# A change to a kernel

A Trainium2 kernel in Tile for eight cores. Each change is traced through the code before it is run; then its result is given, and at the end why.

## The inputs

From the reference program:

~~~python
D_MODEL = 1024
BATCH = 1
SEQ = 1024
DEPTH = 1
N_MEM = 256
DN_HEADS = 4
DN_HEAD_DIM = 128
DN_CONV = 4
DN_CHUNK = 64
SA_HEADS = 4
SA_HEAD_DIM = 64
SA_KV_RANK = 128
IDX_HEADS = 8
IDX_DIM = 64
IDX_TOPK_MAX = 256
QBLOCK = 128
MEM_HEADS = 4
MEM_HEAD_DIM = 64
DN_WIDTH = DN_HEADS * DN_HEAD_DIM
SA_WIDTH = SA_HEADS * SA_HEAD_DIM
MEM_WIDTH = MEM_HEADS * MEM_HEAD_DIM
MIX_WIDTH = DN_WIDTH + SA_WIDTH + MEM_WIDTH
IN_SPLITS = (
    DN_WIDTH, DN_WIDTH, DN_WIDTH, DN_WIDTH, DN_HEADS, DN_HEADS,
    SA_WIDTH, SA_KV_RANK, SA_WIDTH, IDX_HEADS * IDX_DIM, IDX_DIM, IDX_HEADS,
    MEM_WIDTH, MEM_WIDTH,
)
IN_WIDTH = sum(IN_SPLITS)
DEEPNORM_ALPHA = (2.0 * DEPTH) ** 0.25
DEEPNORM_BETA = (8.0 * DEPTH) ** -0.25
LN_EPS = 1e-5
RMS_EPS = 1e-6
kernel_name = 'hybrid_deltanet_dsa_memory_deepnorm'
_drawn_inputs = setup_float32
def setup_float32(seed: int = 0) -> dict:
    key = jax.random.key(0)
    ks = jax.random.split(key, 14)
    nrm = jax.random.normal
    x = nrm(ks[0], (BATCH, SEQ, D_MODEL), jnp.float32)
    mem = nrm(ks[1], (BATCH, N_MEM, D_MODEL), jnp.float32)
    w_in = nrm(ks[2], (DEPTH, D_MODEL, IN_WIDTH), jnp.float32) * D_MODEL ** -0.5
    v0 = 2 * DN_WIDTH
    w_in = w_in.at[:, :, v0:v0 + DN_WIDTH].multiply(DEEPNORM_BETA)
    conv_w = nrm(ks[3], (DEPTH, DN_CONV, 3 * DN_WIDTH), jnp.float32) * DN_CONV ** -0.5
    dn_a_log = jnp.log(jax.random.uniform(ks[4], (DEPTH, DN_HEADS), jnp.float32, 1.0, 16.0))
    dt = jnp.exp(jax.random.uniform(ks[5], (DEPTH, DN_HEADS), jnp.float32,
                                    float(np.log(1e-3)), float(np.log(1e-1))))
    dn_dt_bias = dt + jnp.log(-jnp.expm1(-dt))
    dn_norm_w = 1.0 + 0.02 * nrm(ks[6], (DEPTH, DN_HEAD_DIM), jnp.float32)
    kv_norm_w = 1.0 + 0.02 * nrm(ks[7], (DEPTH, SA_KV_RANK), jnp.float32)
    w_uk = nrm(ks[8], (DEPTH, SA_HEADS, SA_KV_RANK, SA_HEAD_DIM), jnp.float32) * SA_KV_RANK ** -0.5
    w_uv = nrm(ks[9], (DEPTH, SA_HEADS, SA_KV_RANK, SA_HEAD_DIM), jnp.float32) * (SA_KV_RANK ** -0.5 * DEEPNORM_BETA)
    w_mem_kv = nrm(ks[10], (DEPTH, D_MODEL, 2 * MEM_WIDTH), jnp.float32) * D_MODEL ** -0.5
    w_mem_kv = w_mem_kv.at[:, :, MEM_WIDTH:].multiply(DEEPNORM_BETA)
    w_out = nrm(ks[11], (DEPTH, MIX_WIDTH, D_MODEL), jnp.float32) * (MIX_WIDTH ** -0.5 * DEEPNORM_BETA)
    ln_g = 1.0 + 0.02 * nrm(ks[12], (DEPTH, D_MODEL), jnp.float32)
    ln_b = 0.02 * nrm(ks[13], (DEPTH, D_MODEL), jnp.float32)
    return {'x': x, 'mem': mem, 'w_in': w_in, 'conv_w': conv_w, 'dn_a_log': dn_a_log,
            'dn_dt_bias': dn_dt_bias, 'dn_norm_w': dn_norm_w, 'kv_norm_w': kv_norm_w,
            'w_uk': w_uk, 'w_uv': w_uv, 'w_mem_kv': w_mem_kv, 'w_out': w_out,
            'ln_g': ln_g, 'ln_b': ln_b}
def setup_float32(seed=0):
    import zlib
    import numpy as np
    out = dict(_drawn_inputs(seed))
    spreads = {}
    factors = {'mem': 6.608,
     'dn_a_log': 2.915,
     'dn_norm_w': 59.472,
     'kv_norm_w': 26.665,
     'w_uk': 2.796,
     'w_mem_kv': 5.886,
     'ln_g': 8.359,
     'ln_b': 7.939}
    for name, (base, spread) in spreads.items():
        noise = np.random.default_rng([zlib.crc32(name.encode()), seed]).standard_normal(out[name].shape)
        drawn = base * np.exp(spread * noise) if base else spread * noise
        out[name] = __import__('jax').numpy.asarray(drawn.astype(out[name].dtype))
    for name, factor in factors.items():
        out[name] = (out[name] * factor).astype(out[name].dtype)
    return out
def setup_inputs():
    return {k: jnp.asarray(v).astype(jnp.bfloat16) for k, v in setup_float32(0).items()}
~~~

## The kernel

This version passes the check below. Parts that the changes do not touch are left out, as marked.

~~~python
import math
import ml_dtypes
import numpy as np
import concourse.bass as bass
from concourse import mybir
from concourse.libnrt import PhysicalAddress, get_dma_mask_from_physical, logical_to_physical_core_id
F32 = mybir.dt.float32
BF = mybir.dt.bfloat16
FP16 = mybir.dt.float16
A = mybir.AluOpType
AF = mybir.ActivationFunctionType
AX = mybir.AxisListType
GROUPS = [list(range(8))]
ALPHA = 2.0 ** 0.25
NIT = 11
BIS_MID = 3.0
SHIFT = 2.0 ** -10
COARSE = range(1, 9)
def input_shard_spec():
    return {}
def _consts():
    i = np.arange(128)
# ... lines 23 to 30 left out
    cb = np.concatenate([ident, ones] + masks, 1).astype(ml_dtypes.bfloat16)
    maskT = np.where(i[None, :] >= i[:, None], 0.0, -1e30).astype(np.float32)
    cols = np.zeros((128, 16), np.float32)
    cols[:, 0] = 4e-6
# ... lines 35 to 40 left out
    cols[:, 5] = BIS_MID - SHIFT
    cols[:, 8:16] = np.arange(1, 9)[None]
    cf = np.concatenate([maskT, (i[None, :] >= i[:, None]).astype(np.float32), cols], 1).astype(np.float32)
    key = np.arange(1024)
    r, rem = key // 128, key % 128
# ... lines 46 to 49 left out
    k2[1, 0:1024] = kpos % 8
    k2[:, 1024:] = np.repeat(slopes, 128)[None]
    cm = np.zeros((8, 128, 1024), np.float32)
    for p in range(8):
        q = np.arange(128)
        t = (q // 64) * 512 + p * 64 + q % 64
        cm[p] = np.where(kpos[None, :] > t[:, None], -1e4, BIS_MID)
    pc = np.zeros((8, 128, 4), np.float32)
    for p in range(8):
# ... lines 59 to 61 left out
def kernel(tc, ins, outs):
    nc = tc.nc
    V, S, G, T = nc.vector, nc.scalar, nc.gpsimd, nc.tensor
# ... lines 65 to 76 left out
    def mm(tile, out_ap, lhsT, rhs, start=True, stop=True):
        ins_ = T.matmul(out_ap, lhsT=lhsT, rhs=rhs, start=start, stop=stop)
        _chain(tile, ins_)
        return ins_
    def tr(tile, out_ap, in_ap, ident):
        ins_ = T.transpose(out_ap, in_ap, ident)
        _chain(tile, ins_)
        return ins_
    NOSYNC = mybir.DependencyInfo(mybir.DependencyClass.NoSync, mybir.DependencyReason.DATA)
    SYNC = mybir.DependencyInfo(mybir.DependencyClass.Sync, mybir.DependencyReason.DATA)
    def after(a, b, kind=NOSYNC):
        tc.add_manual_dep(a.ins, b.ins.name, kind, reason="order")
    phase = {"pre": None, "members": []}
    def new_phase(name):
        pre = S.preload_act_table_set(name)
        for m in phase["members"]:
            after(pre, m)
        phase["pre"], phase["members"] = pre, []
    def act(out_ap, in_ap, func, **kw):
        ins_ = S.activation(out_ap, in_ap, func, **kw)
        if func in (AF.Ln, AF.Tanh):
            after(ins_, phase["pre"])
            phase["members"].append(ins_)
        return ins_
    def _chain(tile, ins_):
        prev = last.get(id(tile))
        if prev is not None:
            tc.add_manual_dep(
                ins_.ins, prev[1].ins.name,
                mybir.DependencyInfo(mybir.DependencyClass.NoSync, mybir.DependencyReason.DATA),
                reason="order in bank",
            )
        last[id(tile)] = (tile, ins_)
    with tc.sbuf_pool(name="sb", bufs=1) as sb, tc.psum_pool(name="pp", bufs=1) as pp:
        def st(shape, dt, name):
            return sb.tile(shape, dt, name=name)
        def ps(dt=F32, cols=None):
            cols = cols or (512 if dt == F32 else 1024)
            return pp.tile([128, cols], dt, name="ps", tag="ps", bufs=3)
        def qs(dt=F32):
            return pp.tile([128, 512 if dt == F32 else 1024], dt, name="qs", tag="qs", bufs=1)
        def big():
            return pp.tile([128, 1024], F32, name="big", tag="big", bufs=1)
# ... lines 120 to 125 left out
        xh = sb.tile([128, 4, 1024], BF, name="xh", tag="B8a", bufs=1)
# ... lines 127 to 133 left out
        wqi = sb.tile([128, 8, 512], BF, name="wqi", tag="B8b", bufs=1)
        nc.sync.dma_start(wqi[:], win[:, :, 2696:3208])
        mem = sb.tile([128, 2, 1024], BF, name="mem", tag="B4m", bufs=1)
# ... lines 137 to 145 left out
        hsc = st([128, 4], BF, "hsc")
        nc.sync.dma_start(hsc[:, 0:1], ins["dn_dt_bias"][0:1, bass.ds(h, 1)].to_broadcast([128, 1]))
        nc.sync.dma_start(hsc[:, 1:2], ins["dn_a_log"][0:1, bass.ds(h, 1)].to_broadcast([128, 1]))
        nc.sync.dma_start(hsc[:, 2:3], ins["dn_norm_w"].rearrange("o d -> d o"))
        nc.sync.dma_start(cf[:], d_cf[:])
        kvw = st([128, 128], BF, "kvw")
        nc.sync.dma_start(kvw[:], ins["kv_norm_w"][0:1, :].to_broadcast([128, 128]))
        ident = cb[:, 0:128]
        ones = cb[:, 128:256]
# ... lines 155 to 158 left out
        halfc = pc[:, 0:1]
        ident16 = st([128, 128], FP16, "ident16")
        V.tensor_copy(ident16[:], ident)
        qiT = [st([128, 4, 128], FP16, "qiT%d" % e) for e in range(2)]
        for e in range(2):
# ... lines 164 to 168 left out
        with tc.manual_schedule(engines={mybir.EngineType.PE, mybir.EngineType.DVE, mybir.EngineType.Activation}):
# ... lines 170 to 182 left out
            with tc.collective(replica_groups=GROUPS, shared_outs=[allk[:]], sems=1, stream="ag1") as cc:
                cc.remote_dma_broadcast_einops(allk[:], payk[:], remote_sem=cc.sems[0], repeat="R p f -> S p R f")
                tick = st([128, 1], F32, "tick")
                i_tick = G.memset(tick[:], 0.0)
                after(i_tick, i_payk, SYNC)
                cc.wait_inc(cc.sems[0], 16, acquire=[allk[:]])
            wcol = st([128, 8], F32, "wcol")
# ... lines 190 to 194 left out
            for j in range(8):
                V.tensor_scalar(dgs[:, j, :], ident16[:], wcol[:, j : j + 1], None, op0=A.mult)
            for u in range(2):
                p = ps()
# ... lines 199 to 204 left out
            memT = sb.tile([128, 8, 256], BF, name="memT", tag="B4c", bufs=1)
            def mem_t(t):
                p = qs(BF)
                for kt in range(8):
                    tr(p, p[:, kt * 128 : kt * 128 + 128], mem[:, t, kt * 128 : kt * 128 + 128], ident)
                V.tensor_copy(memT[:, :, t * 128 : t * 128 + 128], p[:].rearrange("p (a b) -> p a b", a=8))
            late = []
            def ld(out_ap, in_ap):
                i_ = nc.sync.dma_start(out_ap, in_ap)
                late.append(i_)
                after(i_, i_tick, SYNC)
                if len(late) > 1:
                    after(i_, late[-2])
            ld(xh[:, 2:4, :], xhv[:, 2:4, :])
            ld(xhalo[:], x[0, bass.ds(half * 509, 3), :])
            wdn = sb.tile([128, 8, 4, 128], BF, name="wdn", tag="B8c", bufs=1)
            def load_wdn(b):
                ld(wdn[:, :, b, :], w_in[0][:, bass.ds(h * 128 + 512 * b, 128)].rearrange("(kt p) n -> p kt n", p=128))
# ... lines 223 to 227 left out
            cmk = sb.tile([128, 1024], BF, name="cmk", tag="B2c", bufs=1)
# ... lines 229 to 250 left out
            wom = sb.tile([128, 4, 1024], BF, name="wom", tag="B8a", bufs=1)
            ld(wom[64:128, :, :], ins["w_out"][0, 768:1024, :].rearrange("(kt p) n -> p kt n", p=64))
            xTh = [sb.tile([128, 4, 512], BF, name="xT%d" % e, tag="B4x%d" % e, bufs=1) for e in range(2)]
            def xt(kt, sl=slice(0, 512)):
                return xTh[kt // 4][:, kt % 4, sl]
            xhT = st([128, 8, 4], BF, "xhT")
            wb2 = st([128, 8, 2], BF, "wb2")
            def x_part(t):
                for e in range(2):
                    p = ps(BF)
                    for kt in range(4):
                        tr(p, p[:, kt * 128 : kt * 128 + 128], xh[:, t, (4 * e + kt) * 128 : (4 * e + kt) * 128 + 128], ident)
                    (S.copy if e else V.tensor_copy)(xTh[e][:, :, t * 128 : t * 128 + 128], p[:, 0:512].rearrange("p (a b) -> p a b", a=4))
            def x_halo():
                p = ps(BF)
                for kt in range(8):
                    tr(p, p[:, kt * 4 : kt * 4 + 3], xhalo[:, kt * 128 : kt * 128 + 128], ident[0:3, 0:3])
                V.tensor_copy(xhT[:, :, 0:3], p[:, 0:32].rearrange("p (a b) -> p a b", a=8)[:, :, 0:3])
# ... lines 269 to 271 left out
            def gate_mm():
                gp = gt["p"] = ps()
                for n in range(4):
                    for kt in range(8):
                        mm(gp, gp[:, 2 * n : 2 * n + 2], xt(kt, slice(n * 128, n * 128 + 128)), wb2[:, kt, :], kt == 0, kt == 7)
                graw = gt["raw"] = st([128, 4, 2], F32, "graw")
                S.copy(graw[:], gp[:, 0:8].rearrange("p (a b) -> p a b", a=4))
# ... lines 279 to 283 left out
            def gate_tanh():
                act(g4[:, 0, :], gt["raw"][:, :, 0:1].rearrange("p a o -> p (a o)"), AF.Tanh, scale=0.5)
                G.tensor_scalar(btok[:], g4[:, 0, :], 1.0, 0.5, op0=A.add, op1=A.mult)
            beta = st([128, 512], BF, "beta")
            def gate_beta():
                p = ps()
                for n in range(4):
                    mm(p, p[:, n * 128 : n * 128 + 128], btok[:, n : n + 1].to_broadcast([128, 128]), ident)
                S.copy(beta[:], p[:])
            ga = g4[:, 5, :]
            def hs_prep():
                V.tensor_copy(hs[:, 0:3], hsc[:, 0:3])
                act(nA[:], hs[:, 1:2], AF.Exp)
                V.tensor_scalar(nwh[:], hs[:, 2:3], 0.5, None, op0=A.mult)
            def gate_soft():
                araw = gt["raw"][:, :, 1:2].rearrange("p a o -> p (a o)")
                act(g4[:, 1, :], araw, AF.Abs, bias=hs[:, 0:1])
                act(g4[:, 2, :], g4[:, 1, :], AF.Exp, scale=-1.0)
                act(g4[:, 3, :], g4[:, 2, :], AF.Ln, bias=col(2))
                G.tensor_scalar(g4[:, 4, :], araw, hs[:, 0:1], 0.0, op0=A.add, op1=A.max)
                G.tensor_tensor(g4[:, 4, :], g4[:, 4, :], g4[:, 3, :], op=A.add)
                G.tensor_scalar(ga, g4[:, 4, :], nA[:], -1.0, op0=A.mult, op1=A.mult)
            gcol = st([128, 4], F32, "gcol")
            E = st([128, 512], BF, "E")
# ... lines 308 to 311 left out
            def gate_cum():
                pcum = ps()
                mm(pcum, pcum[:, 0:4], triu, ga)
                S.copy(gcol[:], pcum[:, 0:4])
                grep = gt["rep"] = ps()
                for n in range(4):
                    mm(grep, grep[:, n * 128 : n * 128 + 128], g4[:, 5, n : n + 1].to_broadcast([128, 128]), triu)
            def gate_dec():
                grep = gt["rep"]
                dif = sb.tile([128, 512], F32, name="dif", tag="T2", bufs=6)
# ... lines 322 to 325 left out
                V.tensor_copy(glast[:], grep[:].rearrange("p (n t) -> p n t", n=4)[:, :, 127:128].rearrange("p n o -> p (n o)"))
                act(E[:], dif[:], AF.Exp)
                act(eg[:], grep[:], AF.Exp)
                act(gl[:], glast[:], AF.Exp)
                G.tensor_tensor(gd0[:], glast[:], gcol[:], op=A.subtract)
                act(gdec[:], gd0[:], AF.Exp)
            cd = st([128, 12, 128], BF, "cd")
            G.tensor_tensor(
                cd[:], ident.unsqueeze(1).to_broadcast([128, 12, 128]),
                cw[:].rearrange("p a b -> p (a b)").unsqueeze(2).to_broadcast([128, 12, 128]), op=A.mult)
            hp = st([128, 3, 516], BF, "hp")
            x2 = {}
            kqp = {}
            def kq_proj(b, part=None):
                if part in (None, 0):
                    kqp[b] = ps()
                p = kqp[b]
                for kt in range(8) if part is None else range(4 * part, 4 * part + 4):
                    mm(p, p[:], wdn[:, kt, b, :], xt(kt), kt == 0, kt == 7)
                if part in (None, 1):
                    S.copy(hp[:, b, 3:515], p[:])
            def kq_halo(bs, ring=ps):
                p = ring()
                for b in bs:
                    for kt in range(8):
                        mm(p, p[:, 4 * b : 4 * b + 3], wdn[:, kt, b, :], xhT[:, kt, 0:3], kt == 0, kt == 7)
                n0, n1 = bs[0], bs[-1] + 1
                src = p[:, 4 * n0 : 4 * n1].rearrange("p (a b) -> p a b", b=4)[:, :, 0:3]
                if n0 == 2:
                    S.activation(hp[:, n0:n1, 0:3], src, AF.Copy, scale=halfc)
                else:
                    V.tensor_scalar(hp[:, n0:n1, 0:3], src, halfc, None, op0=A.mult)
            cvp, cth = {}, {}
            def kq_conv_mm(b):
                py = cvp[b] = ps()
                for j in range(4):
                    mm(py, py[:], cd[:, b * 4 + j, :], hp[:, b, j : j + 512], j == 0, j == 3)
            def kq_conv_th(b):
                th = cth[b] = sb.tile([128, 512], F32, name="th", tag="T2", bufs=6)
                act(th[:], cvp[b][:], AF.Tanh, scale=0.5)
            def kq_x2(b):
                x2[b] = st([128, 512], BF, "x2%d" % b)
                V.scalar_tensor_tensor(x2[b][:], cth[b][:], 1.0, cvp[b][:], op0=A.add, op1=A.mult)
            sc = big()
            rls = {}
            def S_(i):
                j, c = i // 2, i % 2
                p = pa.tile([128, 512], F32, name="lg", tag="lg%d" % (i % 3), bufs=1) if i % 3 else qs()
                T.matmul(p[:].rearrange("p (a b) -> p a b", a=4), lhsT=qiT[j % 2][:, j // 2, :], rhs=allk[:, 4 * c : 4 * c + 4, :], start=True, stop=True)
                rl = rls[i] = sb.tile([128, 512], FP16, name="rl", tag="rl", bufs=4)
                if c == 0:
                    S.activation(rl[:], p[:], AF.Relu)
                else:
                    V.tensor_scalar(rl[:], p[:], 0.0, None, op0=A.max)
            def A_(i):
                j, c = i // 2, i % 2
                T.matmul(sc[:, 512 * c : 512 * c + 512], lhsT=dgs[:, j, :], rhs=rls[i][:], start=j == 0, stop=j == 7)
            xn = {}
            pn = {}
            def rstd(key, sq, mul, add):
                p = ps()
                for n in range(4):
                    mm(p, p[:, n : n + 1], sq[:, n * 128 : n * 128 + 128], ones[:, 0:1])
                r4 = st([128, 4], F32, "r4%s" % key)
                rb4 = pn[key] = st([128, 4], BF, "rb4%s" % key)
                if key == "o":
                    act(r4[:], p[:, 0:4], AF.Identity, scale=mul, bias=col(3))
                else:
                    V.tensor_scalar(r4[:], p[:, 0:4], mul, add, op0=A.mult, op1=A.add)
                G.tensor_tensor(rb4[:], r4[:], col(6).to_broadcast([128, 4]), op=A.pow)
            def rep_row(rb4):
                p = ps()
                for n in range(4):
                    mm(p, p[:, n * 128 : n * 128 + 128], rb4[:, n : n + 1].to_broadcast([128, 128]), ident)
                return p
            def norm_a(b):
                sq = sb.tile([128, 512], BF, name="sq", tag="sq", bufs=2)
                V.tensor_tensor(sq[:], x2[b][:], x2[b][:], op=A.mult)
                if b == 1:
                    rstd(b, sq, 1.0, 4e-6)
                else:
                    rstd(b, sq, 128.0, 128 * 4e-6)
            def norm_b(b):
                p = rep_row(pn[b])
                xn[b] = st([128, 512], BF, "xn%d" % b)
                V.tensor_tensor(xn[b][:], x2[b][:], p[:], op=A.mult)
# ... lines 412 to 414 left out
            def ck_a():
                pc_ = ckp[0] = qs()
                for kt in range(8):
                    mm(pc_, pc_[:, 0:128], xoT[:, kt, :], wc[:, kt, :], kt == 0, kt == 7)
                S.activation(cj[:], pc_[:, 0:128], AF.Square, scale=128.0 ** -0.5, accum_out=css[:, 0:1])
                G.tensor_scalar(css[:, 1:2], css[:, 0:1], 1e-6, None, op0=A.add)
                G.tensor_tensor(css[:, 2:3], css[:, 1:2], col(6), op=A.pow)
            def ck_b():
                pc_ = ckp[0]
                V.scalar_tensor_tensor(pay1[:, 128:256], pc_[:, 0:128], css[:, 2:3], kvw[:], op0=A.mult, op1=A.mult)
                pct = qs(FP16)
                tr(pct, pct[:, 0:128], pay1[:, 128:256], ident16[:])
                S.copy(pay1[:, 0:128], pct[:, 0:128])
                with tc.collective(replica_groups=GROUPS, shared_outs=[all1[:]], sems=1, stream="ag1c") as cc:
                    cc.remote_dma_broadcast_einops(all1[:], pay1[:], remote_sem=cc.sems[0], repeat="R p f -> S p R f")
                    cc.wait_inc(cc.sems[0], 16, acquire=[all1[:]])
# ... lines 431 to 473 left out
            csl = [slice(n * 128, n * 128 + 128) for n in range(4)]
            b4 = lambda ap: ap.unsqueeze(1).to_broadcast([128, 4, 128])
            v4 = lambda t: t[:].rearrange("p (a b) -> p a b", a=4)
            kq_halo([0])
            A_(8)
            S_(10)
            LT = st([128, 512], BF, "LT")
# ... lines 481 to 484 left out
            X = st([128, 512], BF, "X0")
            XT = st([128, 512], BF, "XT0")
            L1 = st([128, 512], BF, "L1")
            V.tensor_tensor(v4(L1), v4(LT), b4(lmask[0]), op=A.mult)
            V.tensor_tensor(v4(XT), b4(ident), v4(L1), op=A.subtract)
            kq_conv_mm(0)
            kq_conv_th(0)
# ... lines 492 to 494 left out
            def mask_l(lv):
                Lss[lv] = sb.tile([128, 512], BF, name="Ls", tag="Ls", bufs=6)
                (V if lv < 3 else G).tensor_tensor(v4(Lss[lv]), v4(LT), b4(lmask[lv]), op=A.mult)
            mask_l(1)
            p = ps()
# ... lines 500 to 510 left out
            def inv_a(lv, g):
                p = ps()
                for n in range(2):
                    mm(p, p[:, c2[n]], Lss[lv][:, csl[2 * g + n]], Xg[g][:, c2[n]])
                P1 = P1s[g] = sb.tile([128, 256], BF, name="P1", tag="P1%d" % g, bufs=2)
                S.activation(P1[:], p[:, 0:256], AF.Copy, scale=-1.0)
            def inv_b(lv, g):
                P1 = P1s[g]
# ... lines 519 to 522 left out
                if lv < 6:
# ... lines 524 to 527 left out
                    XX = sb.tile([128, 512], BF, name="XX", tag="Xq%d" % g, bufs=2)
# ... lines 529 to 555 left out
            mask_l(4)
            pa_pool.__exit__(None, None, None)
            pb_pool = tc.psum_pool(name="pb", bufs=1)
            pb = pb_pool.__enter__()
            def big1():
                return pb.tile([128, 1024], F32, name="big1", tag="big1", bufs=1)
# ... lines 562 to 566 left out
            scs = sb.tile([128, 1024], F32, name="scs", tag="B4a", bufs=1)
            V.scalar_tensor_tensor(scs[:], sc[:], rB, cmk[:], op0=A.mult, op1=A.add)
            sch = sb.tile([128, 1024], FP16, name="sch", tag="B2d", bufs=1)
            G.tensor_copy(sch[:], scs[:])
# ... lines 571 to 574 left out
            cjk = sb.tile([128, 1024], BF, name="cjk", tag="cjk", bufs=1)
            def bisect(k):
                m_ = mid[:, k : k + 1]
                w_ = 2.0 ** -k
                V.tensor_scalar(cjk[:], (sch if k in COARSE else scs)[:], m_, 0.0, op0=A.is_ge, op1=A.add, accum_out=cnt[:, k : k + 1])
                V.tensor_scalar(uu[:, k : k + 1], cnt[:, k : k + 1], 255.5, w_, op0=A.is_ge, op1=A.mult)
                V.scalar_tensor_tensor(mid[:, k + 1 : k + 2], uu[:, k : k + 1], -w_ / 2 + SHIFT * ((k + 1 in COARSE) - (k in COARSE)), m_, op0=A.add, op1=A.add)
            ngm = sb.tile([128, 1024], BF, name="ngm", tag="B2b", bufs=1)
            def bisect_end():
                wl = 2.0 ** -NIT
                lo, hi, rr = bis[:, 2:3], bis[:, 3:4], bis[:, 4:5]
                V.tensor_scalar(lo, mid[:, NIT : NIT + 1], -wl, None, op0=A.add)
                V.tensor_scalar(hi, mid[:, NIT : NIT + 1], wl, None, op0=A.add)
                V.tensor_scalar(uu[:, NIT : 2 * NIT], cnt[:], 255.5, -1e5, op0=A.is_ge, op1=A.mult)
                V.scalar_tensor_tensor(uu[:, NIT : 2 * NIT], cnt[:], -256.0, uu[:, NIT : 2 * NIT], op0=A.add, op1=A.add)
                V.tensor_reduce(rr, uu[:, NIT : 2 * NIT], axis=AX.X, op=A.max, negate=True)
                cand = sb.tile([128, 1024], F32, name="cand", tag="B4e", bufs=1)
                V.scalar_tensor_tensor(cand[:], scs[:], hi, scs[:], op0=A.is_lt, op1=A.mult)
                top = st([128, 24], F32, "top")
                V.max(top[:, 0:8], cand[:])
                V.scalar_tensor_tensor(top[:, 8:16], cf[:, 264:272], rr, top[:, 0:8], op0=A.is_equal, op1=A.mult, accum_out=top[:, 16:17])
                thr = bis[:, 5:6]
                V.tensor_tensor(thr, lo, top[:, 16:17], op=A.max)
                V.tensor_scalar(ngm[:], scs[:], thr, -1e30, op0=A.is_lt, op1=A.mult)
# ... lines 599 to 605 left out
            U = st([128, 512], BF, "U")
            NT = st([128, 512], BF, "NT")
            Qp = st([128, 512], BF, "Qp")
            def f_conv(js):
                for j in js:
                    mm(pv, pv[:, 512:1024], cd[:, 8 + j, :], hp[:, 2, j : j + 512], j == 0, j == 3)
            def f_vact():
                S.activation(vraw[:], pv[:, 512:1024], AF.Copy, scale=0.5)
                th = sb.tile([128, 512], F32, name="th", tag="T2", bufs=6)
                act(th[:], vraw[:], AF.Tanh)
                G.tensor_scalar(th[:], th[:], 1.0, None, op0=A.add)
                G.tensor_tensor(x2[2][:], th[:], vraw[:], op=A.mult)
                G.tensor_tensor(vbT[:], x2[2][:], beta[:], op=A.mult)
            def f_v(ks):
                for kt in ks:
                    mm(pv, pv[:, 0:512], wdn[:, kt, 2, :], xt(kt), kt == 0, kt == 7)
            def f_z(ks):
                for kt in ks:
                    mm(bz, bz[:, 0:512], wdn[:, kt, 3, :], xt(kt), kt == 0, kt == 7)
            def f_km():
                for kt in range(8):
                    mm(bz, bz[0:64, 512:768], wkv[:, kt, 0, :], memT[:, kt, :], kt == 0, kt == 7)
            def f_vm(t):
                for kt in range(8):
                    mm(bz, bz[:, 768 + 64 * t : 832 + 64 * t], memT[:, kt, t * 128 : t * 128 + 128], wkv[:, kt, 1, :], kt == 0, kt == 7)
            def f_qz(ks):
                for kt in ks:
                    mm(pr, pr[:, 0:512], wqz[:, kt, :, :].rearrange("p a b -> p (a b)"), xt(kt), kt == 0, kt == 7)
            def f_zs(ks):
                for kt in ks:
                    mm(pzs, pzs[:, 0:256], xoT[:, kt, :], wzs[:, kt, :], kt == 0, kt == 7)
            inv_a(3, 0)
            inv_a(3, 1)
            pv = big1()
            f_v([0, 1])
            bisect(0)
# ... lines 642 to 664 left out
            gdf = sb.tile([128, 512], F32, name="gdf", tag="T2", bufs=6)
            G.tensor_tensor(v4(gdf), b4(ident), gl[:].unsqueeze(2).to_broadcast([128, 4, 128]), op=A.mult)
            bisect(3)
            inv_b(5, 0)
            inv_b(5, 1)
            f_conv([0, 1, 2, 3])
            S.activation(vraw[:], pv[:, 512:1024], AF.Copy, scale=0.5)
            bz = big()
            ck_b()
            inv_a(6, 0)
            inv_a(6, 1)
            f_km()
            vth = st([128, 512], BF, "vth")
            act(vth[:], vraw[:], AF.Tanh)
            G.tensor_tensor(vbT[:], vraw[:], beta[:], op=A.mult)
            G.tensor_tensor(x2[2][:], vth[:], vbT[:], op=A.mult)
# ... lines 681 to 693 left out
            XT = XTend
            bisect(5)
            bisect(6)
            V.tensor_tensor(v4(kd), ptk[:, 512:1024].rearrange("p (a b) -> p a b", a=4), gdec[:].unsqueeze(2).to_broadcast([128, 4, 128]), op=A.mult)
            f_vm(0)
            f_vm(1)
            p = ps()
            for n in range(4):
                mm(p, p[:, csl[n]], XT[:, csl[n]], Bk[:, csl[n]])
            S.activation(Wn[:], p[:], AF.Copy, scale=-1.0)
            f_z(range(4))
            pbv = ps()
# ... lines 706 to 723 left out
            AT = st([128, 512], BF, "AT")
# ... lines 725 to 731 left out
            PQh = [sb.tile([128, 2, 1024], FP16, name="PQ%d" % e, tag="B4x%d" % e, bufs=1) for e in range(2)]
            PQ = [PQh[hh // 2][:, hh % 2, :] for hh in range(4)]
            lat = st([128, 512], FP16, "lat")
            sp_, pt_t, tp_, sm_ = {}, {}, {}, {}
            def at_s(hh):
                p = sp_[hh] = big() if hh % 2 == 0 else big1()
                for c in range(2):
                    cs = slice(512 * c, 512 * c + 512)
                    mm(p, p[:, cs].rearrange("p (a b) -> p a b", a=4), qab[:, hh * 128 : hh * 128 + 128], all1[:, 4 * c : 4 * c + 4, 0:128], True, False)
                    mm(p, p[:, cs], k2[:, 1024 + hh * 128 : 1152 + hh * 128], k2[:, cs], False, True)
            def at_max(hh):
                sm = sm_[hh] = sb.tile([128, 1024], F32, name="sm", tag="B4e" if hh % 2 else "B4a", bufs=1)
                V.tensor_tensor_reduce(sm[:], sp_[hh][:], ngm[:], -1.0, 3e38, A.add, A.min, ast[:, hh : hh + 1])
            def at_exp(hh):
                act(PQ[hh], sm_[hh][:], AF.Exp, scale=-1.0, bias=ast[:, hh : hh + 1], accum_out=ast[:, 4 + hh : 5 + hh])
            def at_t(hh, ring=None):
                if ring:
                    b_ = ring()
                    p = tp_[hh] = [b_[:, 0:512], b_[:, 512:1024]]
                else:
                    b_, p = None, [ps(), ps()]
                    tp_[hh] = [p[0][:], p[1][:]]
                for r in range(8):
                    mm(b_ or p[r // 4], p[r // 4][:, (r % 4) * 128 : (r % 4) * 128 + 128], PQ[hh][:, r * 128 : r * 128 + 128], ident16[:])
            def at_cp(hh):
                p = tp_[hh]
                PT = pt_t[hh] = sb.tile([128, 1024], FP16, name="PT", tag="PT", bufs=2)
                S.copy(PT[:, 0:512], p[0])
                V.tensor_copy(PT[:, 512:1024], p[1])
            def at_l(hh):
                for r in range(8):
                    mm(plat, plat[:, hh * 128 : hh * 128 + 128], all1[:, r, 128:256], pt_t[hh][:, r * 128 : r * 128 + 128], r == 0, r == 7)
            def at_lc(hh):
                S.activation(lat[:, hh * 128 : hh * 128 + 128], plat[:, hh * 128 : hh * 128 + 128], AF.Copy, scale=1.0 / 64)
            pmq = st([128, 4, 256], FP16, "pmq")
            pmT = st([128, 2, 512], FP16, "pmT")
            pms = {}
            def ma_s(u):
                p = pms[u] = ps()
                for t in range(2):
                    mm(p, p[:, t * 256 : t * 256 + 256], qm[0:64, (2 * u + t) * 128 : (2 * u + t) * 128 + 128], kmT[:])
            def ma_m(u):
                V.tensor_reduce(mst[:, 2 * u : 2 * u + 2], pms[u][:].rearrange("p (a b) -> p a b", a=2), axis=AX.X, op=A.max, negate=True)
            def ma_e(u):
                for t in (2 * u, 2 * u + 1):
                    act(pmq[:, t, :], pms[u][:, (t % 2) * 256 : (t % 2) * 256 + 256], AF.Exp, bias=mst[:, t : t + 1], accum_out=mst[:, 4 + t : 5 + t])
            dgm = dgs[:, 0:4, :]
            def ma_n():
                V.reciprocal(mst[:, 8:12], mst[:, 4:8])
                V.tensor_scalar(mst[:, 8:12], mst[:, 8:12], 4.0, None, op0=A.mult)
                G.tensor_tensor(dgm, b4(ident16[:]), mst[:, 8:12].unsqueeze(2).to_broadcast([128, 4, 128]), op=A.mult)
            def ma_t(u):
                p = ps()
                for t in range(4):
                    mm(p, p[:, t * 128 : t * 128 + 128], pmq[:, t, u * 128 : u * 128 + 128], dgm[:, t, :])
                (V.tensor_copy if u else S.copy)(pmT[:, u, :], p[:])
            states = [st([128, 256], BF, "sp0")]
            G.memset(states[0][:, 0:128], 0.0)
            G.tensor_copy(states[0][:, 128:256], ident)
            def scan(n):
                w_ = 256 if n < 3 else 128
                cur = states[-1]
                p = ps()
                mm(p, p[:, 0:w_], gdg[:, n, :], cur[:, 0:w_], True, False)
                mm(p, p[:, 0:w_], gdl[:, n, :], cur[:, 0:w_], False, False)
                mm(p, p[:, 0:w_], NT[:, csl[n]], cur[:, 0:w_], False, False)
                mm(p, p[:, 0:128], kd[:, csl[n]], U[:, csl[n]], False, True)
                nb = st([128, 256], BF, "sp%d" % (n + 1))
                S.copy(nb[:, 0:w_], p[:, 0:w_])
                states.append(nb)
            pqs = qs()
            def f_qs(blk):
                for kt in range(8):
                    mm(pqs, pqs[:, blk * 128 : blk * 128 + 128], wbq[:, kt, 8 + blk * 128 : 136 + blk * 128], xoT[:, kt, :], kt == 0, kt == 7)
            scan(0)
            f_qs(0)
            scan(1)
            f_qs(1)
            qsT = st([128, 256], FP16, "qsT")
            S.activation(qsT[:], pqs[:, 0:256], AF.Copy, scale=0.125)
            pwt = qs(BF)
            for hp2 in range(2):
                tr(pwt, pwt[:, hp2 * 128 : hp2 * 128 + 128], wuk[:, 2 * hp2 : 2 * hp2 + 2, :].rearrange("p a b -> p (a b)"), ident)
            bisect(9)
            scan(2)
# ... lines 817 to 819 left out
            scan(3)
            all2 = st([128, 8, 128], BF, "all2")
            with tc.collective(replica_groups=GROUPS, shared_outs=[all2[:]], sems=1, stream="ag2") as cc:
                cc.remote_dma_broadcast_einops(all2[:], states[4][:, 0:128], remote_sem=cc.sems[0], repeat="R p f -> S p R f")
                cc.wait_inc(cc.sems[0], 16, acquire=[all2[:]])
            qab = st([128, 512], FP16, "qab")
            pqa = ps()
            for hh in range(4):
                mm(pqa, pqa[:, hh * 128 : hh * 128 + 128], wukT[:, hh, :], qsT[:, (hh // 2) * 128 : (hh // 2) * 128 + 128])
            S.copy(qab[:], pqa[:])
            bisect(10)
            pr = qs()
            f_qz(range(8))
            r8 = st([128, 768], FP16, "r8")
            S.activation(r8[:, 0:512], pr[:], AF.Copy, scale=0.125)
            qm = r8
            at_s(0)
            at_s(1)
            th = sb.tile([128, 512], F32, name="th", tag="T2", bufs=6)
            act(th[:], zraw[:], AF.Tanh, scale=0.5)
            sz = st([128, 512], BF, "sz")
            G.tensor_scalar(th[:], th[:], 1.0, nwh[:], op0=A.add, op1=A.mult)
            G.tensor_tensor(sz[:], th[:], zraw[:], op=A.mult)
            pq = ps()
            for n in range(4):
                mm(pq, pq[:, csl[n]], ident, qgT[:, csl[n]], True, False)
                mm(pq, pq[:, csl[n]], Wn[:, csl[n]], AT[:, csl[n]], False, True)
            S.copy(Qp[:], pq[:])
            pzs = qs()
            f_zs(range(8))
            pgm = ps()
            for n in range(4):
                mm(pgm, pgm[:, csl[n]], states[n][:, 128:256], Qp[:, csl[n]])
            Gm = st([128, 512], BF, "Gm")
            S.copy(Gm[:], pgm[:])
            S.activation(r8[:, 512:768], pzs[:, 0:256], AF.Copy, scale=0.125)
            po = ps()
            mm(po, po[:], states[0][:, 0:128], Qp[:], True, False)
            for n in range(4):
                mm(po, po[:, csl[n]], U[:, csl[n]], AT[:, csl[n]], False, False)
                if n:
                    mm(po, po[:, csl[n]], states[n][:, 0:128], Qp[:, csl[n]], False, False)
            S0b = st([128, 128], BF, "S0b")
            bisect_end()
            V.tensor_scalar(S0b[:], all2[:, bass.ds(h * 2, 1), :].rearrange("p o f -> p (o f)"), halfc, None, op0=A.mult)
            at_max(0)
            at_max(1)
            mm(po, po[:], S0b[:], Gm[:], False, True)
            osq = st([128, 512], BF, "osq")
            at_exp(0)
            S.activation(osq[:], po[:], AF.Square)
            at_s(2)
            pay3 = st([128, 8, 64], BF, "pay3")
            all4 = st([128, 8, 64], BF, "all4")
            mst = st([128, 12], F32, "mst")
            ma_s(0)
            rstd("o", osq, 1.0 / 128, 1e-6)
            at_exp(1)
            szm = st([128, 512], BF, "szm")
            th = sb.tile([128, 512], F32, name="th", tag="T2d", bufs=2)
            act(th[64:128, :], r8[64:128, 0:512], AF.Tanh, scale=4.0)
            szs = st([128, 256], BF, "szs")
            th2 = sb.tile([128, 512], F32, name="th", tag="T2d", bufs=2)
            act(th2[:, 0:256], r8[:, 512:768], AF.Tanh, scale=4.0)
            at_max(2)
            ma_m(0)
            at_s(3)
            ot = sb.tile([128, 512], F32, name="ot", tag="T2", bufs=6)
            V.tensor_tensor(ot[:], po[:], sz[:], op=A.mult)
            at_t(0)
            ma_e(0)
            at_cp(0)
            ma_s(1)
            por = rep_row(pn["o"])
            pay2 = st([128, 8, 64], BF, "pay2")
            all3 = st([128, 8, 64], BF, "all3")
            at_max(3)
            at_exp(2)
            ma_m(1)
            V.tensor_tensor(pay2[:].rearrange("p a b -> p (a b)"), ot[:], por[:], op=A.mult)
            with tc.collective(replica_groups=GROUPS, shared_outs=[all3[:]], sems=1, stream="a2a") as cc:
                cc.remote_dma_broadcast_einops(all3[:], pay2[:], remote_sem=cc.sems[0], rearrange="R p S f -> S p R f")
                cc.wait_inc(cc.sems[0], 16, acquire=[all3[:]])
            G.tensor_scalar(th[64:128, :], th[64:128, :], 1.0, None, op0=A.add)
            G.tensor_tensor(szm[64:128, :], th[64:128, :], r8[64:128, 0:512], op=A.mult)
            ma_e(1)
            ma_n()
            G.tensor_scalar(th2[:, 0:256], th2[:, 0:256], 1.0, None, op0=A.add)
            i_szs = G.tensor_tensor(szs[:], th2[:, 0:256], r8[:, 512:768], op=A.mult)
            plat = qs()
            at_l(0)
            at_t(1)
            at_cp(1)
            at_exp(3)
            at_l(1)
            ma_t(0)
            at_t(2, big)
            ma_t(1)
            at_cp(2)
            pom = ps()
            for u in range(2):
                mm(pom, pom[64:128, :], vmt[:, u, :], pmT[:, u, :], u == 0, u == 1)
            V.tensor_tensor(pay3[64:128, :, :], pom[64:128, :].rearrange("p (a b) -> p a b", a=8), szm[64:128, :].rearrange("p (a b) -> p a b", a=8), op=A.mult)
            with tc.collective(replica_groups=GROUPS, shared_outs=[all4[64:128]], sems=1, stream="a2m") as cc:
                cc.remote_dma_broadcast_einops(all4[64:128], pay3[64:128], remote_sem=cc.sems[0], rearrange="R p S f -> S p R f")
                cc.wait_inc(cc.sems[0], 16, acquire=[all4[64:128]])
            at_t(3)
            new_phase("natural_log_exp_and_others")
            at_cp(3)
            py = big()
            for c in range(2):
                cs = slice(512 * c, 512 * c + 512)
                for hh in range(4):
                    mm(py, py[:, cs], all3[:, 2 * hh : 2 * hh + 2, :].rearrange("p a b -> p (a b)"), wo[:, hh, cs], hh == 0, False)
            at_l(2)
            at_l(3)
            for c in range(2):
                cs = slice(512 * c, 512 * c + 512)
                for hh in range(4):
                    mm(py, py[:, cs], all4[64:128, 2 * hh : 2 * hh + 2, :].rearrange("p a b -> p (a b)"), wom[64:128, hh, cs], False, False)
            S.activation(lat[:], plat[:], AF.Copy, scale=1.0 / 64)
            V.reciprocal(ast[:, 8:12], ast[:, 4:8])
            ztn = sb.tile([128, 256], F32, name="ztn", tag="T2d", bufs=2)
            V.tensor_tensor(ztn[:].rearrange("p (a b) -> p a b", a=4), szs[:].rearrange("p (a b) -> p a b", a=4), ast[:, 8:12].unsqueeze(2).to_broadcast([128, 4, 64]), op=A.mult)
            osq_ = st([128, 256], BF, "osq_")
            p = qs()
            for hh in range(4):
                mm(p, p[:, hh * 64 : hh * 64 + 64], lat[:, hh * 128 : hh * 128 + 128], wuv[:, hh, :])
            V.scalar_tensor_tensor(osq_[:], p[:, 0:256], 256.0, ztn[:], op0=A.mult, op1=A.mult)
            osT = st([128, 256], BF, "osT")
            p = qs(BF)
            for e in range(2):
                tr(p, p[:, e * 128 : e * 128 + 128], osq_[:, e * 128 : e * 128 + 128], ident)
            S.copy(osT[:], p[:, 0:256])
            for c in range(2):
                cs = slice(512 * c, 512 * c + 512)
                for hp2 in range(2):
                    mm(py, py[:, cs], osT[:, hp2 * 128 : hp2 * 128 + 128], wo[:, 4 + hp2, cs], False, hp2 == 1)
            lngb = sb.tile([128, 2, 1024], BF, name="lngb", tag="B4c", bufs=1)
            lng, lnb = lngb[:, 0, :], lngb[:, 1, :]
            ld(lng, ins["ln_g"][0:1, :].to_broadcast([128, 1024]))
            ld(lnb, ins["ln_b"][0:1, :].to_broadcast([128, 1024]))
            pb_pool.__exit__(None, None, None)
        z = sb.tile([128, 1024], F32, name="z", tag="B4a", bufs=1)
        lnc = st([128, 8], F32, "lnc")
        for c in range(2):
            cs = slice(512 * c, 512 * c + 512)
            V.scalar_tensor_tensor(z[:, cs], xo[:, cs], ALPHA, py[:, cs], op0=A.mult, op1=A.add, accum_out=lnc[:, 6 + c : 7 + c])
        V.tensor_tensor(lnc[:, 0:1], lnc[:, 6:7], lnc[:, 7:8], op=A.add)
        V.tensor_scalar(lnc[:, 1:2], lnc[:, 0:1], -1.0 / 1024, None, op0=A.mult)
        V.tensor_scalar(lnc[:, 5:6], lnc[:, 0:1], -1.0 / 32768, None, op0=A.mult)
        zj = sb.tile([128, 1024], BF, name="zj", tag="B2b", bufs=1)
        S.activation(zj[:], z[:], AF.Square, scale=1.0 / 32, bias=lnc[:, 5:6], accum_out=lnc[:, 2:3])
        act(lnc[:, 3:4], lnc[:, 2:3], AF.Ln, bias=col(4))
        act(lnc[:, 4:5], lnc[:, 3:4], AF.Exp, scale=-0.5)
        z1 = sb.tile([128, 1024], F32, name="z1", tag="B4e", bufs=1)
        V.scalar_tensor_tensor(z1[:], z[:], lnc[:, 1:2], lng, op0=A.add, op1=A.mult)
        zo = sb.tile([128, 1024], BF, name="zo", tag="B2c", bufs=1)
        for c in range(2):
            cs = slice(512 * c, 512 * c + 512)
            V.scalar_tensor_tensor(zo[:, cs], z1[:, cs], lnc[:, 4:5], lnb[:, cs], op0=A.mult, op1=A.add)
        ov = out[0].rearrange("(a r f) c -> a f r c", a=2, r=8)
        allo = [sb.tile([128, 8, 512], BF, name="allo%d" % c, tag="B8b" if c == 0 else "B8c", bufs=1) for c in range(2)]
        for c in range(2):
            after(G.memset(allo[c][:].rearrange("p a b -> p (a b)").bitcast(F32), 0.0), i_szs)
        with tc.collective(replica_groups=GROUPS, shared_outs=[allo[0][:], allo[1][:]], sems=2, stream="out") as cc:
            for arm in tc.SwitchCoreId([mybir.EngineType.Pool]):
                me = arm.logical % 8
                base = arm.logical - me
                phys = [logical_to_physical_core_id(base + r, arm.node_id_4) for r in range(8)]
                masks = [get_dma_mask_from_physical(phys[r], phys[0]) for r in range(8)]
                dst = PhysicalAddress.from_phys(phys[0], node_id=arm.node_id_4)
                total = sum(bin(m).count("1") for m in masks)
                for c in range(2):
                    cs = slice(512 * c, 512 * c + 512)
                    cc.remote_dma(allo[c][:, me, :], zo[:, cs], remote_sem=cc.sems[c], pid=dst.pnc, routing_id=dst.rid, dma_engine_mask=masks[me])
                for c in range(2):
                    if me == 0:
                        cc.wait_inc(cc.sems[c], total, acquire=[allo[c][:]])
        for c in range(2):
            cs = slice(512 * c, 512 * c + 512)
            nc.sync.dma_start(ov[0][:, :, cs], allo[c][0:64, :, :])
            nc.scalar.dma_start(ov[1][:, :, cs], allo[c][64:128, :, :])
~~~

## The check

Each version is built for the chip and then run in the instruction-level simulator with its race detector on. The run must end, and the outputs must be finite and agree with the reference within bounds. A version can fail by a data race, a semaphore race, a deadlock, NaN or inf, wrong values, a read of memory that it has not written, or a refusal by the build. The simulator fills memory that was never written with NaN and refuses most reads of bytes that still belong to an earlier tile. Tile gives a tile its slot at its first write; tiles of one tag take their slots in the order in which the code first writes them, while other ready work may be reordered; a deadlock over slots is found when the kernel is built.

## Change 1, to the kernel above

~~~diff
--- before.py
+++ after.py
@@ -779,7 +779,7 @@
             def ma_n():
                 V.reciprocal(mst[:, 8:12], mst[:, 4:8])
                 V.tensor_scalar(mst[:, 8:12], mst[:, 8:12], 4.0, None, op0=A.mult)
-                G.tensor_tensor(dgm, b4(ident16[:]), mst[:, 8:12].unsqueeze(2).to_broadcast([128, 4, 128]), op=A.mult)
+                phase["dgm"] = G.tensor_tensor(dgm, b4(ident16[:]), mst[:, 8:12].unsqueeze(2).to_broadcast([128, 4, 128]), op=A.mult)
             def ma_t(u):
                 p = ps()
                 for t in range(4):
@@ -851,8 +851,12 @@
             for n in range(4):
                 mm(pgm, pgm[:, csl[n]], states[n][:, 128:256], Qp[:, csl[n]])
             Gm = st([128, 512], BF, "Gm")
+            bisect_end()
+            at_max(0)
+            at_exp(0)
             S.copy(Gm[:], pgm[:])
             S.activation(r8[:, 512:768], pzs[:, 0:256], AF.Copy, scale=0.125)
+            at_s(2)
             po = ps()
             mm(po, po[:], states[0][:, 0:128], Qp[:], True, False)
             for n in range(4):
@@ -860,78 +864,74 @@
                 if n:
                     mm(po, po[:, csl[n]], states[n][:, 0:128], Qp[:, csl[n]], False, False)
             S0b = st([128, 128], BF, "S0b")
-            bisect_end()
+            at_max(1)
             V.tensor_scalar(S0b[:], all2[:, bass.ds(h * 2, 1), :].rearrange("p o f -> p (o f)"), halfc, None, op0=A.mult)
-            at_max(0)
-            at_max(1)
             mm(po, po[:], S0b[:], Gm[:], False, True)
             osq = st([128, 512], BF, "osq")
-            at_exp(0)
-            S.activation(osq[:], po[:], AF.Square)
-            at_s(2)
+            at_exp(1)
             pay3 = st([128, 8, 64], BF, "pay3")
             all4 = st([128, 8, 64], BF, "all4")
             mst = st([128, 12], F32, "mst")
             ma_s(0)
+            at_s(3)
+            S.activation(osq[:], po[:], AF.Square)
+            ma_m(0)
+            at_max(2)
             rstd("o", osq, 1.0 / 128, 1e-6)
-            at_exp(1)
-            szm = st([128, 512], BF, "szm")
-            th = sb.tile([128, 512], F32, name="th", tag="T2d", bufs=2)
-            act(th[64:128, :], r8[64:128, 0:512], AF.Tanh, scale=4.0)
-            szs = st([128, 256], BF, "szs")
-            th2 = sb.tile([128, 512], F32, name="th", tag="T2d", bufs=2)
-            act(th2[:, 0:256], r8[:, 512:768], AF.Tanh, scale=4.0)
-            at_max(2)
-            ma_m(0)
-            at_s(3)
+            ma_e(0)
+            at_t(0)
+            at_exp(2)
             ot = sb.tile([128, 512], F32, name="ot", tag="T2", bufs=6)
             V.tensor_tensor(ot[:], po[:], sz[:], op=A.mult)
-            at_t(0)
-            ma_e(0)
+            ma_s(1)
             at_cp(0)
-            ma_s(1)
+            ma_m(1)
+            ma_e(1)
+            ma_n()
+            at_max(3)
+            at_exp(3)
             por = rep_row(pn["o"])
             pay2 = st([128, 8, 64], BF, "pay2")
             all3 = st([128, 8, 64], BF, "all3")
-            at_max(3)
-            at_exp(2)
-            ma_m(1)
             V.tensor_tensor(pay2[:].rearrange("p a b -> p (a b)"), ot[:], por[:], op=A.mult)
             with tc.collective(replica_groups=GROUPS, shared_outs=[all3[:]], sems=1, stream="a2a") as cc:
                 cc.remote_dma_broadcast_einops(all3[:], pay2[:], remote_sem=cc.sems[0], rearrange="R p S f -> S p R f")
                 cc.wait_inc(cc.sems[0], 16, acquire=[all3[:]])
-            G.tensor_scalar(th[64:128, :], th[64:128, :], 1.0, None, op0=A.add)
-            G.tensor_tensor(szm[64:128, :], th[64:128, :], r8[64:128, 0:512], op=A.mult)
-            ma_e(1)
-            ma_n()
-            G.tensor_scalar(th2[:, 0:256], th2[:, 0:256], 1.0, None, op0=A.add)
-            i_szs = G.tensor_tensor(szs[:], th2[:, 0:256], r8[:, 512:768], op=A.mult)
             plat = qs()
             at_l(0)
-            at_t(1)
+            at_t(1, big)
             at_cp(1)
-            at_exp(3)
+            szm = st([128, 512], BF, "szm")
+            th = sb.tile([128, 512], F32, name="th", tag="T2d", bufs=2)
+            act(th[64:128, :], r8[64:128, 0:512], AF.Tanh, scale=4.0)
+            ma_t(0)
+            ma_t(1)
             at_l(1)
-            ma_t(0)
-            at_t(2, big)
-            ma_t(1)
+            at_t(2, big1)
             at_cp(2)
             pom = ps()
             for u in range(2):
                 mm(pom, pom[64:128, :], vmt[:, u, :], pmT[:, u, :], u == 0, u == 1)
+            G.tensor_scalar(th[64:128, :], th[64:128, :], 1.0, None, op0=A.add)
+            G.tensor_tensor(szm[64:128, :], th[64:128, :], r8[64:128, 0:512], op=A.mult)
             V.tensor_tensor(pay3[64:128, :, :], pom[64:128, :].rearrange("p (a b) -> p a b", a=8), szm[64:128, :].rearrange("p (a b) -> p a b", a=8), op=A.mult)
             with tc.collective(replica_groups=GROUPS, shared_outs=[all4[64:128]], sems=1, stream="a2m") as cc:
                 cc.remote_dma_broadcast_einops(all4[64:128], pay3[64:128], remote_sem=cc.sems[0], rearrange="R p S f -> S p R f")
                 cc.wait_inc(cc.sems[0], 16, acquire=[all4[64:128]])
             at_t(3)
+            szs = st([128, 256], BF, "szs")
+            th2 = sb.tile([128, 512], F32, name="th", tag="T2d", bufs=2)
+            act(th2[:, 0:256], r8[:, 512:768], AF.Tanh, scale=4.0)
+            G.tensor_scalar(th2[:, 0:256], th2[:, 0:256], 1.0, None, op0=A.add)
+            G.tensor_tensor(szs[:], th2[:, 0:256], r8[:, 512:768], op=A.mult)
+            at_cp(3)
             new_phase("natural_log_exp_and_others")
-            at_cp(3)
+            at_l(2)
             py = big()
             for c in range(2):
                 cs = slice(512 * c, 512 * c + 512)
                 for hh in range(4):
                     mm(py, py[:, cs], all3[:, 2 * hh : 2 * hh + 2, :].rearrange("p a b -> p (a b)"), wo[:, hh, cs], hh == 0, False)
-            at_l(2)
             at_l(3)
             for c in range(2):
                 cs = slice(512 * c, 512 * c + 512)
@@ -981,7 +981,7 @@
         ov = out[0].rearrange("(a r f) c -> a f r c", a=2, r=8)
         allo = [sb.tile([128, 8, 512], BF, name="allo%d" % c, tag="B8b" if c == 0 else "B8c", bufs=1) for c in range(2)]
         for c in range(2):
-            after(G.memset(allo[c][:].rearrange("p a b -> p (a b)").bitcast(F32), 0.0), i_szs)
+            after(G.memset(allo[c][:].rearrange("p a b -> p (a b)").bitcast(F32), 0.0), phase["dgm"])
         with tc.collective(replica_groups=GROUPS, shared_outs=[allo[0][:], allo[1][:]], sems=2, stream="out") as cc:
             for arm in tc.SwitchCoreId([mybir.EngineType.Pool]):
                 me = arm.logical % 8
~~~

### Trace

1. Hunks in order.
- `ma_n` stores its Pool instruction in `phase["dgm"]`.
- `bisect_end`, `at_max(0)` and `at_exp(0)` move ahead of the `Gm` copy, and `at_s(2)` ahead of `po` (tags B4a, B4e, B4x0, big).
- `at_max(1)`, `at_exp(1)`, `at_s(3)`, the `ma_*` steps, `at_t(0)`, `at_exp(2)` and `at_exp(3)` are reordered around the `po` norm (ps, big1, B4a, B4e, PT).
- `at_t(1)` goes to `big` and `at_t(2)` to `big1`. The tanh tiles (T2d) and szm/szs work move later. `at_l(2)` precedes `py`.
- The `allo` memsets get their edge from `phase["dgm"]` instead of `i_szs`.

2. PSUM budget: ps 3 banks, qs 1, big 2, big1 2, which is 8 in total. No tag or size changes. PE, DVE and ACT are under `tc.manual_schedule`, so a slot wait against the written order could become a cycle.

3. Can the early `at_max(0)` overwrite `scs`? Both use B4a. `bisect_end` reads `scs` last in the `ngm` line, which precedes `at_max(0)` on DVE. `cand` in B4e is read by `V.max`, before `sm` of `at_max(1)`. `ngm` is written before use. All readers precede the new owners.

4. Does `at_exp(0)` reach PQ over live x data? PQh[0] takes B4x0, formerly `xTh[0]`. The last printed reader is `f_qz(range(8))`, earlier in PE order, and PE needs nothing from `at_exp(0)` to reach it. Likewise `at_exp(2)` and B4x1.

5. big and big1: `at_s(0)` takes big and `at_s(1)` big1. `at_s(2)` needs `at_max(0)`, which waits only on bisection and `at_s(0)`. `at_s(3)` needs `at_max(1)`, placed before `S0b`. `at_t(1, big)` needs `at_max(2)`; `at_t(2, big1)` needs `at_max(3)`; `py = big()` needs both halves of `at_cp(1)`. Each is earlier on its queue.

6. ps ring, first trips: pq is freed by the Qp copy and pgm by the `Gm` copy; po stays live. `ma_s(0)` and the `rstd` tile fill the ring. ACT runs Square, r4, then `ma_e(0)`, freeing those two. `at_t(0)` takes them while po is still held. `ma_s(1)` then needs one slot; `ot` on DVE follows `at_max(2)` and frees po without needing `ma_s(1)` or `at_cp(0)`. No cycle.

7. Middle trip: `at_exp(2)` waits for `at_max(2)`, whose B4a slot waits for `at_exp(0)`, long issued. ACT then does `at_cp(0)` and `ma_e(1)`; DVE does its `at_cp(0)` half, `ma_m(1)`, and the reciprocal that waits on `ma_e(1)`. `ma_e(1)` needs only `ma_s(1)` and `ma_m(1)`. `at_max(3)` takes B4e from `at_exp(1)`, already earlier on ACT; `at_exp(3)` follows. `por` finds slots freed by `at_cp(0)` and `ma_e(1)`.

8. Last trips: PT has two buffers. `at_cp(2)` needs `at_l(0)` and `at_cp(3)` needs `at_l(1)`, both before the matching `at_t` on PE. `at_t(3)` takes two ps slots; ma_t's are emptied by the pmT copies and pom by pay3. pay3 waits for Pool's szm, which needs only the Tanh issued after `at_cp(1)`. No later ACT work is required.

9. Accumulation: does moving `at_l(2)` disturb `py` or plat? The Trainium skill's PSUM page says a first matmul clears bits across its bank, so overlapping open groups are the danger. plat's groups run one after another on separate columns, and `py` is in other banks. In `po`, only the `states[0]` matmul starts; inserted matmuls write other banks.

10. Names and tables: `th` for szm is bound before its Tanh and both Pool uses; `th2` likewise. The third T2d tile, `ztn`, can reuse th's slot once szm has read it: DVE reaches ztn after pay3. `new_phase` follows every Tanh and every `at_exp`, and its member list includes both moved Tanhs. It rewrites only "pre" and "members", so "dgm" survives. `mst` and `dgm` exist before `ma_m(0)` and `ma_n`.

11. Can the memsets run too early? `phase["dgm"]` is an earlier Pool instruction, so the edge closes no loop. B8b and B8c still need their former readers; printed wdn reads end before this region, while some B8b owners may be unseen. Peers write allo only within the collective declaring `shared_outs=[allo[0][:], allo[1][:]]`, after the memsets in trace order. Ready signals exist for this, though their exact placement is unprinted.

12. Collectives keep the order a2a, a2m, out. pay2 depends on `ot`, `por` and Pool's pow, none of which waits on a peer's a2a data. The only added engine work is none; operand quadrants are unchanged.

13. Nothing found fails. The riskiest new access is the early `at_s(2)` into big, closed by `at_max(0)` now standing directly after `bisect_end()`. The Pool order around allo is the remaining uncertainty. The forecast is that the version should pass.

Verdict before the run: it passes the check (chance of passing: 84 in 100).

### Result

The version passed the check.

## Why change 1 passed

A near version deadlocked:

~~~text
concourse.bass_interp.DeadlockException: Deadlock detected!
Tile qs_1284 (needed by I-1285, InstMatmult from kernel.py::78) is waiting for a slot of tag 'qs' (without tag= or offset=, a tile's tag is its name) of pool 'pp' (bufs=1); all of that tag's slots are held by qs_1165.
If the tiles on a line above must be live at the same time, raise bufs= for their tag or give some of them another tag.
Core 0, ins I-1286, InstMatmult from kernel.py::78 deadlocked waiting for instruction I-1285, InstMatmult from kernel.py::78 to start in instruction I-1286
[cut]
~~~

From that version to this one:

~~~diff
--- before.py
+++ after.py
@@ -856,4 +856,5 @@
             at_exp(0)
             S.copy(Gm[:], pgm[:])
+            S.activation(r8[:, 512:768], pzs[:, 0:256], AF.Copy, scale=0.125)
             at_s(2)
             po = ps()
@@ -901,5 +902,4 @@
             at_t(1, big)
             at_cp(1)
-            S.activation(r8[:, 512:768], pzs[:, 0:256], AF.Copy, scale=0.125)
             szm = st([128, 512], BF, "szm")
             th = sb.tile([128, 512], F32, name="th", tag="T2d", bufs=2)
~~~

The tight place is tag `qs`, `bufs=1`. `pzs = qs()` holds its only slot until `S.activation(r8[:, 512:768], pzs[:, 0:256], AF.Copy, scale=0.125)` reads it. `plat = qs()` wants that slot at its first write, in `at_l(0)`. In this version the copy stands directly after `S.copy(Gm[:], pgm[:])`. It needs only `f_zs(range(8))`, and ACT reaches it before anything that depends on `plat`.

The near version put the copy after `at_cp(1)`. Under `tc.manual_schedule` that closes a ring. `at_l(0)` waits for the `pzs` slot. The slot waits for the copy, which stands behind `at_cp(1)` on ACT. `at_cp(1)` waits for `at_t(1, big)`, which stands behind `at_l(0)` on PE.

The message names the pool rule: `qs_1284` needs the slot held by `qs_1165`, and the matmul I-1286 waits for I-1285 to start. The message prints no variable names, but the lines that differ fix them: the one moved line is the only reader of `pzs`, so `qs_1165` is `pzs`, and the next tile of the tag in the written order, first written by `mm`, is `plat`, so `qs_1284` is `plat`. The one-slot tag and the written orders come from the code. The cycle was found before a program existed.

The trace in hindsight. The outcome was reached without the deciding check: step 2 gives qs one bank, but no step asks when `pzs` frees it for `plat = qs()`. Step 5 follows only `big` and `big1`, step 6 only the `ps` ring, and step 13 names `at_s(2)` as the riskiest access. Step 2's warning that a slot wait "against the written order could become a cycle" was the right question and was never put to `qs`. The result settles for the simulator the open doubt of step 11 about unseen B8b owners and the placement of ready signals, both resting on unprinted parts. It settles nothing about the chip.

To carry over. When work is reordered under `tc.manual_schedule` around a tag with `bufs=1`, check that the last reader of the old tile stands, on its engine, before everything that waits for the first write of the next tile of that tag, or for work that stands behind that write on the writing engine.
